# A change to a kernel

A Trainium2 kernel in raw Bass. Each change is traced through the code before it is run; then its result is given, and at the end why.

## The inputs

From the reference program:

~~~python
D_MODEL = 1024
BATCH = 1
SEQ = 256
DEPTH = 1
MOBA_HEADS = 8
MOBA_HEAD_DIM = 64
MOBA_BLOCK = 256
MOBA_TOPK = 3
MOBA_Q_CHUNK = 32
GLA_HEADS = 4
GLA_DK = D_MODEL // 2 // GLA_HEADS
GLA_DV = D_MODEL // GLA_HEADS
GLA_GATE_RANK = 16
GLA_GATE_TAU = 16.0
GLA_CHUNK = 64
T5_BUCKETS = 32
T5_MAX_DIST = 128
D_FF = 4 * D_MODEL
EPS = 1e-6
MOBA_WIDTH = MOBA_HEADS * MOBA_HEAD_DIM
GLA_K_WIDTH = GLA_HEADS * GLA_DK
GLA_V_WIDTH = GLA_HEADS * GLA_DV
IN_SPLIT_SIZES = (MOBA_WIDTH, MOBA_WIDTH, MOBA_WIDTH,
                  GLA_K_WIDTH, GLA_K_WIDTH, GLA_V_WIDTH, GLA_GATE_RANK, GLA_V_WIDTH,
                  D_MODEL, D_MODEL)
IN_SPLIT_POINTS = tuple(sum(IN_SPLIT_SIZES[:i + 1]) for i in range(len(IN_SPLIT_SIZES) - 1))
D_IN = sum(IN_SPLIT_SIZES)
DEPTH_2 = 2
N_EVEN = (DEPTH_2 + 1) // 2
N_ODD = DEPTH_2 // 2
RMS_EPS = 1e-6
LN_EPS = 1e-5
W_A = D_MODEL
CONV_K = 31
A_GROUPS = 8
H_B = 4
DQK_B = D_MODEL // (2 * H_B)
DV_B = D_MODEL // H_B
W_B = H_B * DV_B
def setup_inputs(seed=0):
    out = dict(first_inputs(seed))
    for name, value in second_inputs(seed + 1).items():
        if name != "x":
            out[name + "_2"] = value
    return out
def setup_inputs(seed=0):
    import zlib
    import numpy as np
    out = dict(_drawn_inputs(seed))
    spreads = {}
    factors = {'moba_q_norm_g': 5.94,
     'moba_k_norm_g': 7.471,
     'even_conv_b_2': 3.439,
     'even_gn_b_2': 6.295,
     'even_hn_g_2': 2.911,
     'odd_g_q_2': 8.0,
     'odd_g_kv_2': 4.124}
    for name, (base, spread) in spreads.items():
        noise = np.random.default_rng([zlib.crc32(name.encode()), seed]).standard_normal(out[name].shape)
        drawn = base * np.exp(spread * noise) if base else spread * noise
        out[name] = jnp.asarray(drawn.astype(out[name].dtype))
    for name, factor in factors.items():
        out[name] = (out[name] * factor).astype(out[name].dtype)
    return out
~~~

## The kernel

This version passes the check below. Parts that the changes do not touch are left out, as marked.

~~~python
import math
from contextlib import ExitStack
import concourse.bass as bass
from concourse import mybir
F32 = mybir.dt.float32
F32R = mybir.dt.float32r
I32 = mybir.dt.int32
ALU = mybir.AluOpType
ACT = mybir.ActivationFunctionType
AX = mybir.AxisListType
P = 128
TOK = 256
NT = TOK // P
D = 1024
FF = 4096
NEG = -1e30
UNIT = 1024
RAW, SPLIT = 4, 5
# ... lines 19 to 23 left out
VEC_ROWS = {}
VEC_LOADS = [("gbias", "gla_gate_bias"), ("gout", "gla_out_norm_g"), ("norm2", "norm2_g"),
             ("epre", "even_g_pre_2"), ("hn", "even_hn_g_2"), ("opre", "odd_g_pre_2"),
             ("gq", "odd_g_q_2"), ("gkv", "odd_g_kv_2")]
def vec_plan(named):
    at = 0
    for name, n in named:
        VEC_ROWS[name] = (at, n)
        at += n
    return at
VECS = vec_plan([("gbias", 4), ("gout", 2), ("norm2", 8), ("mq", 1), ("mk", 1),
                 ("epre", 8), ("hn", 8), ("opre", 8), ("gq", 3), ("gkv", 2)])
def program(nc, A, out):
    ctx = ExitStack()
    with ctx:
# ... lines 39 to 41 left out
        def sem(name):
            if name not in sems:
                sems[name] = ctx.enter_context(nc.semaphore(name))
            return sems[name]
        w_in, e_in, o_in = A["w_in"][0], A["even_w_in_2"][0], A["odd_w_in_2"][0]
        CH, UN, CI = [], [], {}
        def chunk(name, w, n0, nn, kts, acts, part=None):
            if name not in CI:
                CI[name] = len(CH)
                CH.append(dict(name=name, nn=nn, kts=kts, acts=acts, units=[], parts=[]))
            ks = part or range(kts)
            per = max(1, UNIT // nn)
            units = []
            k = ks[0]
            while k <= ks[-1]:
                nk = 1 if len(UN) < 8 else min(per, ks[-1] + 1 - k)
                units.append(len(UN))
                UN.append((w, k, nk, n0, nn))
# ... lines 60 to 62 left out
        def chunk_heads(name, w, h0, kts, acts, per):
            CI[name] = len(CH)
            units = [len(UN) + i for i in range(4 // per)]
            for i in range(4 // per):
                UN.append((w, 0, kts, P * (h0 + per * i), P * per))
            CH.append(dict(name=name, nn=512, kts=kts, acts=acts, units=units, parts=[units]))
        for name, n0 in [("mq", 0), ("mk", 512), ("mv", 1024)]:
            chunk(name, w_in, n0, 512, 8, "n1")
        chunk("glow", w_in, 3328, 272, 8, "n1")
        for name, n0 in [("gq", 1536), ("gk", 2048), ("gv0", 2560), ("gv1", 3072),
                         ("go0", 3600), ("go1", 4112), ("gm0", 4624), ("gm1", 5136),
                         ("gg0", 5648), ("gg1", 6160)]:
            chunk(name, w_in, n0, 256 if name == "gv1" else 512, 8, "n1")
        for n in range(2):
            chunk(f"bm{n}", A["w_branch_moba"][0], 512 * n, 512, 4, "ym")
            chunk(f"bg{n}", A["w_branch_gla"][0], 512 * n, 512, 8, "yg")
        for part in (range(0, 4), range(4, 8)):
            for n in range(2):
                chunk(f"wo{n}", A["w_out"][0], 512 * n, 512, 8, "mix", part)
        for n in range(8):
            chunk(f"up{n}", A["w_up"][0], 512 * n, 512, 8, "n2")
        for n in range(2):
            chunk(f"dn{n}", A["w_down"][0], 512 * n, 512, 32, "u")
        if STAGES >= 2:
            for name, n0 in [("ea0", 0), ("eg", 6912), ("eb0", 1024), ("ea1", 512), ("eb1", 1536), ("eq", 3072), ("ek", 3584),
                             ("ev0", 4096), ("ev1", 4608), ("eo0", 5120), ("ew0", 6144), ("eo1", 5632),
                             ("ew1", 6656), ("ez0", 2048), ("ez1", 2560)]:
                chunk(name, e_in, n0, {"eg": 272, "ew1": 256}.get(name, 512), 8, "en")
            for part in (range(8, 16), range(0, 8)):
                for n in range(2):
                    chunk(f"ey{n}", A["even_w_out_2"][0], 512 * n, 512, 16, "ey", part)
        if STAGES >= 3:
            ukv, uq = A["odd_w_ukv_2"][0], A["odd_w_uq_2"][0]
# ... lines 96 to 110 left out
            chunk("ofd", A["odd_w_fd_2"][0], 0, 512, 4, "fr")
            for part in (range(8, 12), range(0, 8)):
                for n in range(2):
                    chunk(f"oy{n}", A["odd_w_out_2"][0], 512 * n, 512, 12, "oy", part)
# ... lines 115 to 119 left out
        AUX += [("glT",), ("qk0", 0), ("qk0", 1)] + [("qk1", p, i) for i in range(2) for p in range(2)]
# ... lines 121 to 143 left out
        raw = [sb(f"raw{i}", [P, UNIT]) for i in range(RAW)]
# ... lines 145 to 148 left out
        raw += [XN[:, i // 2, 512 * (i % 2):512 * (i % 2) + 512] for i in range(4)]
# ... lines 150 to 153 left out
        n1g_in, n1g = sb("n1g_in", [P, P]), sb("n1g", [P, 8])
        vec_in, vec = sb("vec_in", [P, P]), sb("vec", [P, P])
# ... lines 156 to 159 left out
        junk = sb("junk", [P, D])
        acc = [ctx.enter_context(nc.psum_tensor(f"acc{i}", [P, 512], F32)) for i in range(4)]
        aux = [ctx.enter_context(nc.psum_tensor(f"aux{i}", [P, 512], F32)) for i in range(4)]
        def gain(name, k):
            r = VEC_ROWS[name][0] + k
# ... lines 165 to 177 left out
        gup = sb("gup", [96, 512], F32R, c=c1g)
# ... lines 179 to 182 left out
        glT = sb("glT", [96, TOK], F32R, c=c1)
        gup_in = sb("gup_in", [96, 512], c=c1)
# ... lines 185 to 192 left out
                    ap.rearrange("p a b c -> p (a b c)") if len(ap.shape) == 4 else \
                    ap.rearrange("p a b c d -> p (a b c d)")
            return ap
        P0 = PR[:, 0:1024].rearrange("p (h s) -> p h s", h=8)
# ... lines 197 to 203 stand in the diff
        KI = flat(QKN[:, 1]).rearrange("p (h c) -> p h c", h=4)
        BK, BQ = QKT[:, 0, :, 0:P], QKT[:, 0, :, P:TOK]
        GX = flat(QKT[:, 1, 0:2]).rearrange("p (h c) -> p h c", h=4)
        OG = PR[:, 0:2048].rearrange("p (t n) -> p t n", t=2)
# ... lines 208 to 219 left out
        if STAGES >= 2:
# ... lines 221 to 260 left out
            def spectrum(b, w):
                return SOB[:, b, 512 * w:512 * w + 512] if b < 2 else junk[:, 512 * w:512 * w + 512]
# ... lines 263 to 306 left out
        def bank(key):
            return aux[PLACE[key] % 4]
# ... lines 309 to 311 left out
        def aux_free(ins, key):
            ins.then_inc(sem(f"aux_free{PLACE[key] % 4}"), 1)
# ... lines 314 to 316 left out
        def aux_done(e, key):
# ... lines 318 to 321 left out
            e.wait_ge(sem(f"aux_free{i % 4}"), i // 4 + 1)
# ... lines 323 to 327 left out
        def acc_of(c, t):
            return acc[2 * (CI[c] % 2) + t][:, 0:CH[CI[c]]["nn"]]
# ... lines 330 to 333 left out
        def joined_bank(e, n, m):
# ... lines 335 to 338 left out
            return bank(("up", n, m - 2))
# ... lines 340 to 346 left out
        def lo_wait(e, u):
            if u in BY_POOL:
                e.wait_ge(sem("lo_done_pool"), BY_POOL.index(u) + 1)
# ... lines 350 to 353 left out
        def lo_part(e, u):
            e.wait_ge(sem("hi_done"), u + 1)
            return e.tensor_tensor(w_view(wlo[u % SPLIT], u), w_view(raw[slot(u)], u),
                                   w_view(whi[u % SPLIT], u).bitcast(F32), ALU.subtract)
        def loads_by(u):
            return sum(UN[v][2] if len(UN[v][0].shape) == 3 else 1 for v in range(u + 1) if slot(v) == slot(u))
        def w_view(buf, u):
            _, _, nk, _, nn = UN[u]
            return buf[:, 0:nk * nn]
# ... lines 363 to 366 left out
        def act_tile(name, k):
# ... lines 368 to 380 left out
                key = ("on", k // 2)
            if name == "n1" and k < 2:
                key = ("n1a", k)
            hi, lo, o = WHERE[name]
# ... lines 385 to 391 stand in the diff
        def _(sp):
            def load_input(n):
                cs = (slice(0, P), slice(P, 2 * P), slice(2 * P, 512), slice(512, 1024))[n]
# ... lines 395 to 403 stand in the diff
                if len(w.shape) == 2:
                    dst = dst.rearrange("p (k n) -> p k n", k=nk)
                    src = w[k * P:(k + nk) * P, n0:n0 + nn].rearrange("(k p) n -> p k n", p=P)
                else:
                    d = w.shape[2]
                    dst = dst.rearrange("p (k h d) -> p k h d", k=nk, d=d)
                    for i in range(nk - 1):
                        sp.dma_start(dst[:, i], w[(k + i) * P:(k + i + 1) * P, n0 // d:(n0 + nn) // d]
                                     ).then_inc(sem(f"raw_in{slot(u)}"), 16)
                    dst, src = dst[:, nk - 1], w[(k + nk - 1) * P:(k + nk) * P, n0 // d:(n0 + nn) // d]
                sp.dma_start(dst, src).then_inc(sem(f"raw_in{slot(u)}"), 16)
            for i, (t, cs) in enumerate([(0, cs) for cs in OUT_PARTS[0]] + [(1, cs) for cs in OUT_PARTS[1]]):
                if i != 3:
                    sp.wait_ge(sem("h_out"), 4 + i + 1)
                    sp.dma_start(out[0, t * P:(t + 1) * P, cs], H[:, t, cs]).then_inc(sem("stored"), 16)
            sp.wait_ge(sem("stored"), 16 * 5)
        @block.gpsimd
        def _(pool):
            chain = Chain(pool, "pool_chain")
            pool.memset(n1g_in[:, :], 0.0).then_inc(sem("n1g_zero"), 1)
            pool.memset(vec_in[:, :], 0.0).then_inc(sem("vec_zero"), 1)
# ... lines 425 to 430 left out
            pool.dma_start(t5x[0:32, :], A["t5_bias"]).then_inc(sem("t5_in"), 16)
            pool.dma_start(onehot, A["onehot"]).then_inc(sem("t5_in"), 16)
            chain(pool.memset(gup_in[:, :], 0.0))
            for a in range(3):
                pool.dma_start(gup_in[32 * a:32 * a + 16, :], A["gla_gate_up"][0]).then_inc(sem("gup_in"), 16)
# ... lines 436 to 441 stand in the diff
            pool.dma_start(A["skew"][:, 0], bias_rows).then_inc(sem("bias_out"), 16)
            pool.wait_ge(sem("bias_out"), 16)
            for a in range(2):
                src = bass.AP(tensor=A["skew"].tensor, offset=A["skew"].offset + 512 * P * a,
                              ap=[[1, P], [1024 * P, 4], [1, TOK]])
# ... lines 447 to 454 stand in the diff
                pool.affine_select(out=GA[:, t], in_=GA[:, t], compare_op=ALU.is_ge, fill=0.0, base=0,
                                   pattern=[[0, 4], [1, P]], channel_multiplier=-1).then_inc(sem("ga_masked"), 1)
            if STAGES >= 2:
# ... lines 458 to 460 left out
                rows = A["dft_s"].rearrange("n (a c) -> n a c", a=2)
                pool.memset(TAPS, 0.0)
                chain(pool.memset(FW, 0.0))
                for g in range(3):
                    pool.dma_start(SOB[TAP_ROWS[g], 0, :], A["even_conv_w_2"][0]).then_inc(sem("wcv_in"), 16)
# ... lines 466 to 469 left out
                odd = A["dft_s"].rearrange("(f two) (a c) -> f two a c", two=2, a=2)
# ... lines 471 to 474 left out
                pool.dma_start(gbias[:, :], A["even_b_gate_2"][0].partition_broadcast(P)).then_inc(sem("gbias_in"), 16)
                pool.dma_start(cvb[:, :], A["even_conv_b_2"][0].partition_broadcast(P)).then_inc(sem("cvb_in"), 16)
# ... lines 477 to 482 left out
                pool.dma_start(gng[:, :], A["even_gn_g_2"][0].partition_broadcast(P)).then_inc(sem("gn_in"), 16)
                pool.dma_start(gnb[:, :], A["even_gn_b_2"][0].partition_broadcast(P)).then_inc(sem("gn_in"), 16)
# ... lines 485 to 492 left out
                pool.dma_start(A["skew"][0, 0:4], flat(RM)).then_inc(sem("rm_out"), 16)
                pool.wait_ge(sem("rm_out"), 16)
                rows = bass.AP(tensor=A["skew"].tensor, offset=A["skew"].offset, ap=[[0, P], [512, 4], [1, 512]])
# ... lines 496 to 505 left out
                pool.dma_start(post_g, A["even_g_post_2"][0].partition_broadcast(P)).then_inc(sem("post_in"), 16)
            if STAGES >= 3:
                pool.wait_ge(sem("h_out"), 4)
                pool.dma_start(pos_i[:, :], A["positions_2"][0].rearrange("(t p) -> p t", p=P),
                               allow_slow_non_contiguous=True).then_inc(sem("pos_in"), 16)
                pool.dma_start(invf[:, :], A["inv_freq"].partition_broadcast(P)).then_inc(sem("pos_in"), 16)
                pool.dma_start(dft_s[:, :], A["dft_s"].rearrange("(t p) n -> p t n", p=P)).then_inc(sem("dft_in"), 16)
                pool.dma_start(dft_c[:, :], A["dft_c"].rearrange("a p n -> p a n")).then_inc(sem("dft_in"), 16)
                pool.dma_start(post2[:, :], A["odd_g_post_2"][0].partition_broadcast(P)).then_inc(sem("post_in"), 16)
        @block.scalar
        def _(act):
# ... lines 517 to 519 left out
            def use(tables):
                if loaded[0] != tables:
                    act.preload_act_table_set(tables)
                    loaded[0] = tables
            def pump(c, ahead=SPLIT - 1):
                last = min(CH[CI[c]]["units"][-1] + ahead, len(UN) - 1)
                while at[0] <= last:
                    u = at[0]
                    act.wait_ge(sem(f"raw_in{slot(u)}"), 16 * loads_by(u))
                    if u >= SPLIT:
                        act.wait_ge(sem("units_used"), u - SPLIT + 1)
                    act.activation(w_view(whi[u % SPLIT], u), w_view(raw[slot(u)], u), ACT.Copy
                                   ).then_inc(sem("hi_done"), 1)
                    at[0] += 1
            def split_hi(name, ks, g=None):
                for j in range(ks[0] // 2, (ks[-1] + 2) // 2):
                    key = ("tr", name, j)
                    aux_wait(act, key)
                    for i in range(min(2, ks[-1] + 1 - 2 * j)):
                        hi = act_tile(name, 2 * j + i)[0]
                        if g is None:
                            ins = act.activation(hi, halves(key)[:, i], ACT.Copy)
                        else:
                            ins = act.activation(hi, halves(key)[:, i], ACT.Copy, scale=g(2 * j + i))
                    ins.then_inc(sem("hi_split"), 1)
            def rstd(ap, n, eps=0):
                use("natural_log_exp_and_others")
                chain(act.activation(ap, ap, ACT.Ln, scale=1.0 / n, bias=epsc[0:ap.shape[0], eps:eps + 1]))
                return act.activation(ap, ap, ACT.Exp, scale=-0.5)
            def norm_stats(i, before):
                for t in range(NT):
                    before(t)
                    chain(act.activation(junk[:, :], H[:, t], ACT.Square, accum_out=stat[:, 2 * i + t:2 * i + t + 1]))
# ... lines 553 to 555 left out
                return stat[:, 2 * i + t:2 * i + t + 1]
            TABLES = {ACT.Sigmoid: "sigmoid_and_others", ACT.Silu: "silu_and_others"}
            def copy_out(c, dst, t, func=ACT.Copy, scale=1.0):
                if func in TABLES:
# ... lines 560 to 576 stand in the diff
            for k in range(2):
                aux_wait(act, ("n1a", k))
                act.activation(a_hi[:, k], bank(("n1a", k))[:, 0:TOK], ACT.Copy, scale=n1g[:, k:k + 1]
                               ).then_inc(sem("first_hi"), 1)
            pump("mq", -6)
            pump("mq", -5)
            split_hi("n1", range(2, 4), lambda k: n1g[:, k:k + 1])
            pump("mq", -4)
# ... lines 585 to 592 stand in the diff
                pump(c)
                for t in range(NT):
                    acc_wait(act, c, t)
                    act.activation(QKN[:, w, t], acc_of(c, t), ACT.Square, scale=rms(0, t)).then_inc(sem("q_square"), 1)
# ... lines 597 to 603 left out
            for t in range(NT):
                acc_wait(act, "glow", t)
                act.activation(GV[:, t, 768:1024], acc_of("glow", t)[:, 0:256], ACT.Copy, scale=rms(0, t))
                acc_free(act.activation(gl[:, t].rearrange("p (a r) -> p a r", a=3)[:, :, 0:16],
                                        acc_of("glow", t)[:, 256:272].unsqueeze(1).to_broadcast([P, 3, 16]),
                                        ACT.Copy, scale=rms(0, t)), "glow")
            pump("gq")
# ... lines 611 to 618 stand in the diff
                    ins = act.activation(PX[:, h], PX[:, h], ACT.Exp, bias=pst[:, 0, t, h:h + 1],
                                         accum_out=pst[:, 1, t, h:h + 1])
                ins.then_inc(sem("p_exp"), 1)
                if t == 0:
# ... lines 623 to 643 left out
            def probabilities_out(n0, n1):
                for i in range(n0, n1):
                    q0 = TURNED_Q[i]
                    if i < 2:
                        dst, src = PTQ[:, q0:q0 + 4, 0, ::-1], bank(("pt", i))[:, :].rearrange("p (q k) -> p q k", q=4)
                    else:
                        dst, src = PTQ[:, q0:q0 + 2, 1:3, ::-1], bank(("pt", i))[:, :].rearrange("p (q b k) -> p q b k", q=2, b=2)
                    aux_wait(act, ("pt", i))
                    aux_free(act.activation(dst, src, ACT.Copy), ("pt", i))
# ... lines 653 to 662 left out
            for i, dst in enumerate((flat(GA[:, 0]), flat(GA[:, 1]), flat(GX))):
                aux_wait(act, ("ga", i))
                aux_free(act.activation(dst, bank(("ga", i))[:, :], ACT.Copy), ("ga", i))
# ... lines 666 to 669 left out
            for t in range(NT):
                for i in range(2):
                    aux_wait(act, ("o", t, i))
                    aux_free(act.activation(OG[:, t, 512 * i:512 * i + 512], bank(("o", t, i))[:, :], ACT.Copy),
                             ("o", t, i))
                    aux_done(act, ("o", t, i))
                    for h in (2 * i, 2 * i + 1):
                        ins = act.activation(junk[:, 256 * h:256 * h + 256], OG[:, t, 256 * h:256 * h + 256], ACT.Square,
# ... lines 678 to 695 left out
            use("natural_log_exp_and_others")
# ... lines 697 to 702 left out
            for n in range(9):
                if n < 8:
# ... lines 705 to 707 left out
                    for m in (2, 3, 0, 1) if n else ():
# ... lines 709 to 712 left out
                        act.activation(RB[:, m], joined_bank(act, n, m)[:, TOK:2 * TOK], ACT.Copy).then_inc(sem("up_half"), 1)
                if n >= 1:
                    for j in (2 * n - 2, 2 * n - 1):
                        act.wait_ge(sem("squared"), j + 1)
                        act.activation(flat(u_pair(j)[0]), RL[:, (n - 1) % 2, j % 2], ACT.Copy).then_inc(sem("u_hi"), 1)
            pump("dn0")
            if STAGES >= 2:
                act.wait_ge(sem("wcv_in"), 96)
                act.activation(fw[:, :], FW[:, 1::2], ACT.Copy).then_inc(sem("taps_hi"), 1)
                act.activation(taps[:, :], TAPS, ACT.Copy).then_inc(sem("taps_hi"), 1)
                pump("dn1", -5)
                for n in range(2):
                    key, cs = ("ws", n), slice(512 * n, 512 * n + 512)
                    aux_wait(act, key)
                    act.activation(WS[0:64, 0, cs], bank(key)[0:64, :], ACT.Copy, scale=64.0)
                    act.activation(SOB[64:128, 0, cs], bank(key)[64:128, :], ACT.Copy, scale=64.0)
                    aux_free(act.activation(WS[64:128, 1, cs], bank(key)[64:128, :], ACT.Copy, scale=-64.0), key)
            pump("dn1", 3)
            if STAGES >= 2:
                def squares(c, i, n, t):
                    acc_wait(act, f"{c}{n}", t)
                    act.activation(junk[:, 512 * t:512 * t + 512], acc_of(f"{c}{n}", t), ACT.Square,
# ... lines 735 to 748 left out
                use("natural_log_exp_and_others")
# ... lines 750 to 758 left out
                for t in range(NT):
                    acc_wait(act, "eg", t)
                    act.activation(EZB[:, t], acc_of("eg", t)[:, 0:256], ACT.Copy, scale=rms(2, t)
                                   ).then_inc(sem("zb_copied"), 1)
                pump("eb0")
                use("natural_log_exp_and_others")
                aux_wait(act, ("gat", 1))
                chain(act.activation(flat(RX), bank(("gat", 1))[0:4, :], ACT.Abs))
# ... lines 767 to 771 left out
                def middle_rows(n):
# ... lines 773 to 775 left out
                    for t, own, other in ((0, slice(0, 64), slice(64, P)), (1, slice(64, P), slice(0, 64))):
                        act.wait_ge(sem("u_gated"), 2 * n + t + 1)
                        act.activation(block_rows(1, n)[own], AV[other, t, cs], ACT.Copy).then_inc(sem("u_middle"), 1)
# ... lines 779 to 781 left out
                def channels_out(c, w):
                    for b in range(2):
                        acc_wait(act, c, b)
                        acc_free(act.activation(EQT[:, w, 2 * b:2 * b + 2], acc_of(c, b).rearrange("p (k t) -> p k t", k=2),
                                                ACT.Copy, scale=(1.0, 128.0 ** -0.5)[w]), c)
                def spectra_out(n):
# ... lines 788 to 790 left out
                    for b in BLOCK_ORDER:
                        key = ("fx", n, b)
                        aux_wait(act, key)
                        aux_free(act.activation(spectrum(b, 0), bank(key)[:, :], ACT.Copy), key)
# ... lines 795 to 801 left out
                use("natural_log_exp_and_others")
# ... lines 803 to 820 left out
                def conv_silu(i):
                    use("silu_and_others")
# ... lines 823 to 826 left out
                def numerators(h):
                    act.wait_ge(sem("den"), h + 1)
                    for t in range(NT):
                        aux_free(act.activation(HM[:, t, 256 * h:256 * h + 256], bank(("num", h, 0, t))[:, 0:256],
                                                ACT.Copy, scale=den[:, h, 0, t:t + 1]), ("num", h, 0, t))
                def out_gate(n):
# ... lines 833 to 836 left out
                    for t in range(NT):
# ... lines 838 to 843 left out
                        else:
                            use(TABLES[ACT.Silu])
# ... lines 846 to 862 left out
                for h in range(4):
                    for t in range(NT):
                        ins = act.activation(junk[:, 256 * (2 * (h % 2) + t):256 * (2 * (h % 2) + t) + 256],
# ... lines 866 to 882 left out
                use("natural_log_exp_and_others")
# ... lines 884 to 890 left out
            if STAGES >= 3:
                def tile_hi(t, js):
                    ts = slice(P * t, P * t + P)
                    for j in js:
                        aux_wait(act, ("on", t, j))
                        for i in range(2):
                            k = 2 * j + i
                            ins = act.activation(a_hi[:, k, ts], bank(("on", t, j))[:, P * i:P * i + P], ACT.Copy,
# ... lines 899 to 902 left out
                pump("ey1", 4)
                tile_hi(0, range(2, 4))
                row_scale(1)
                pump("ey1", 5)
# ... lines 907 to 919 stand in the diff
                            act.activation(KR0[:, t], acc_of(c, t)[:, 256:320], ACT.Copy, scale=rms(3, t)
                                           ).then_inc(sem("kr_copied"), 1)
                        ins = act.activation(junk[:, 512 * t:512 * t + n], acc_of(c, t)[:, 0:n], ACT.Square,
                                             scale=rms(3, t), accum_out=cst[:, w, t:t + 1])
# ... lines 924 to 926 left out
                    for t in range(NT):
                        ins = act.activation(cst[:, w, t:t + 1], cst[:, w, t:t + 1], ACT.Copy, scale=rms(3, t))
                    chain(ins)
                    for t in range(NT):
                        acc_free(act.activation(XN[:, t, 384 * w:384 * w + n], acc_of(c, t)[:, 0:n], ACT.Copy,
# ... lines 932 to 941 left out
                def heads_turned(c, dst, h0, scale):
                    pump(c)
                    for b in range(2):
                        acc_wait(act, c, b)
                        act.activation(dst[:, h0 + 2 * b:h0 + 2 * b + 2],
                                       acc_of(c, b).rearrange("p (h t) -> p h t", h=2), ACT.Copy, scale=scale
                                       ).then_inc(sem("heads_hi"), 1)
                gate("oz0", lambda t: SZC[:, t, 0:512])
                for g in range(4):
                    aux_wait(act, ("dft", g))
                    aux_free(act.activation(ZT[:, TOK * g:TOK * g + TOK], bank(("dft", g))[:, 0:TOK], ACT.Copy), ("dft", g))
                pump("ov0")
                pump("ov1", 2)
                for j in range(2):
                    aux_wait(act, ("tr", "fr", j))
                    act.activation(flat(FAB[:, 2 * j:2 * j + 2]), bank(("tr", "fr", j))[:, :], ACT.Copy
                                   ).then_inc(sem("f_parts"), 1)
                for j in range(2):
                    act.wait_ge(sem("f_rows"), j + 1)
                    for k in (2 * j, 2 * j + 1):
                        ins = act.activation(act_tile("fr", k)[0], FR[:, k], ACT.Copy)
# ... lines 963 to 971 left out
                for t in range(NT):
                    act.wait_ge(sem("qr_ready"), t + 1)
                    act.activation(QRS[:, t, :, 0], QR[:, t].rearrange("p (h f) -> p h f", h=8), ACT.Copy,
                                   scale=192.0 ** -0.5).then_inc(sem("qr_hi"), 1)
                gate("ozd", lambda t: YD[:, t])
                for j in range(4):
                    aux_wait(act, ("qrT", j))
                    aux_free(act.activation(QRT[:, 2 * j:2 * j + 2], halves(("qrT", j)), ACT.Copy), ("qrT", j))
                pump("ofd")
                use("natural_log_exp_and_others")
                def exponentials(h):
# ... lines 983 to 987 left out
                    aux_free(ins, ("os", h))
                def turned(h):
                    aux_wait(act, ("opt", h))
                    aux_free(act.activation(flat(OPT[h % 3]), bank(("opt", h))[:, :], ACT.Copy), ("opt", h))
# ... lines 992 to 1004 left out
                use("natural_log_exp_and_others")
                for t in range(NT):
                    acc_wait(act, "oy0", t)
                    act.activation(junk[:, 512 * t:512 * t + 512], acc_of("oy0", t), ACT.Square,
# ... lines 1009 to 1012 left out
                for t in range(NT):
                    acc_wait(act, "oy1", t)
                    act.activation(junk[:, 512 * t:512 * t + 512], acc_of("oy1", t), ACT.Square,
# ... lines 1016 to 1024 left out
        def _(dve):
            chain = Chain(dve, "dve_chain")
            at = [0]
            def pump(c, ahead=SPLIT - 1, between=None):
                last = min(CH[CI[c]]["units"][-1] + ahead, len(UN) - 1)
                while at[0] <= last:
                    u = at[0]
                    at[0] += 1
                    if u not in BY_POOL:
                        lo_part(dve, u).then_inc(sem("lo_done"), 1)
                        if between:
                            between()
            def split_lo(name, ks, g=None):
                for j in range(ks[0] // 2, (ks[-1] + 2) // 2):
# ... lines 1039 to 1041 left out
                    for i in range(min(2, ks[-1] + 1 - 2 * j)):
                        hi, lo, _ = act_tile(name, 2 * j + i)
                        if g is None:
                            ins = dve.tensor_tensor(lo, halves(key)[:, i], hi.bitcast(F32), ALU.subtract)
                        else:
                            ins = dve.scalar_tensor_tensor(out=lo, in0=halves(key)[:, i], scalar=g(2 * j + i),
                                                           in1=hi.bitcast(F32), op0=ALU.mult, op1=ALU.subtract)
                    aux_free(ins, key)
# ... lines 1050 to 1063 left out
            aux_free(dve.tensor_copy(n1g[:, :], bank(("n1g",))[:, 0:8]), ("n1g",))
            pump("mq", -7)
            for k in range(2):
# ... lines 1067 to 1069 left out
                aux_free(dve.scalar_tensor_tensor(out=a_lo[:, k], in0=bank(key)[:, 0:TOK], scalar=n1g[:, k:k + 1],
                                                  in1=a_hi[:, k].bitcast(F32), op0=ALU.mult, op1=ALU.subtract), key)
            pump("mq", -6)
            pump("mq", -5)
            split_lo("n1", range(2, 4), lambda k: n1g[:, k:k + 1])
            pump("mq", -4)
            split_lo("n1", range(4, 6), lambda k: n1g[:, k:k + 1])
            pump("mq", -3)
            split_lo("n1", range(6, 8), lambda k: n1g[:, k:k + 1])
            pump("mq", 0)
            for w, c in enumerate(("mq", "mk")):
                pump(c)
                if w == 0:
                    aux_wait(dve, ("vec",))
                    aux_free(dve.tensor_copy(vec[:, :], bank(("vec",))[:, 0:P]), ("vec",))
                    dve.wait_ge(sem("t5_in"), 32)
                    chain(dve.tensor_copy(t5p[:, 0], t5x[:, :]))
                    dve.tensor_tensor(t5p[:, 1], t5x[:, :], t5p[:, 0].bitcast(F32), ALU.subtract).then_inc(sem("t5_split"), 1)
                else:
                    aux_wait(dve, ("bias",))
                    dve.wait_ge(sem("rstd"), 1)
                    aux_free(dve.tensor_copy(bias_rows, bank(("bias",))[0:8, :]), ("bias",))
# ... lines 1092 to 1103 left out
            for w in range(2):
                for j in range(2):
# ... lines 1106 to 1108 left out
                    src = bank(key)[:, :].rearrange("p (k q) -> p k q", k=4)
                    aux_free(dve.tensor_scalar(dst[:, :, ::-1] if w == 0 else dst, src, gain(("mq", "mk")[w], 0),
# ... lines 1111 to 1113 left out
            for p in range(2):
                key = ("qk0", p)
                aux_wait(dve, key)
                aux_free(dve.tensor_tensor(P0[:, 4 * p:4 * p + 4], bank(key)[:, :].rearrange("p (h s) -> p h s", h=4),
# ... lines 1118 to 1121 left out
            for i in range(2):
                for p in range(2):
# ... lines 1124 to 1126 left out
                    aux_free(dve.tensor_tensor(P1[:, hs], halves(key), B1[:, hs], ALU.add), key)
# ... lines 1128 to 1154 left out
            dve.tensor_tensor(even, even, flat(bl[:, :, :]).rearrange("p (c a) -> p c a", a=2)[:, :, 0:1].to_broadcast([P, 8, 64]),
                              ALU.subtract).then_inc(sem("g_cum"), 1)
# ... lines 1157 to 1477 left out
            if STAGES >= 3:
# ... lines 1479 to 1559 left out
                for j in range(2):
                    key = ("tr", "fr", j)
                    dve.wait_ge(sem("hi_split"), SPLITS[key] + 1)
                    for k in (2 * j, 2 * j + 1):
                        hi, lo, _ = act_tile("fr", k)
                        ins = dve.tensor_tensor(lo, FR[:, k], hi.bitcast(F32), ALU.subtract)
                    aux_free(ins, key)
                def heads_lo(c, i, hi, lo, h0, scale):
                    for b in range(2):
                        hs = slice(h0 + 2 * b, h0 + 2 * b + 2)
                        dve.wait_ge(sem("heads_hi"), 2 * i + b + 1)
                        acc_free(dve.scalar_tensor_tensor(out=lo[:, hs], in0=acc_of(c, b).rearrange("p (h t) -> p h t", h=2),
                                                          scalar=scale, in1=hi[:, hs].bitcast(F32),
                                                          op0=ALU.mult, op1=ALU.subtract), c)
# ... lines 1574 to 1587 left out
                for t in range(NT):
                    dve.wait_ge(sem("qr_hi"), t + 1)
                    dve.scalar_tensor_tensor(out=QRS[:, t, :, 1], in0=QR[:, t].rearrange("p (h f) -> p h f", h=8),
                                             scalar=192.0 ** -0.5, in1=QRS[:, t, :, 0].bitcast(F32),
                                             op0=ALU.mult, op1=ALU.subtract).then_inc(sem("qr_lo"), 1)
# ... lines 1593 to 1601 left out
                def heads_out(p):
                    key = ("opv", p)
                    aux_wait(dve, key)
                    for h in (2 * p, 2 * p + 1):
                        for t in range(NT):
                            b = bank(key)[:, :].rearrange("p (h t d) -> p h t d", h=2, t=2)[:, h % 2, t]
# ... lines 1608 to 1610 left out
                    aux_free(ins, key)
# ... lines 1612 to 1640 left out
        def _(pe):
            done = [0]
            def product(c, n0=0, n1=None, tiles=range(NT)):
                i, ch = CI[c], CH[CI[c]]
                if i >= 2 and n0 == 0:
                    pe.wait_ge(sem(f"acc_free{i % 2}"), 2 * (i // 2))
                seen = None
                for u in ch["units"][n0:n1]:
# ... lines 1649 to 1651 left out
                    _, k0, nk, _, nn = UN[u]
# ... lines 1653 to 1673 left out
            def product_heads(c):
# ... lines 1675 to 1678 left out
                for j, u in enumerate(ch["units"]):
                    assert u == done[0]
                    done[0] += 1
                    _, _, nk, _, nn = UN[u]
# ... lines 1683 to 1685 left out
                    for m in range(nn // P):
                        h, cs = nn // P * j + m, slice(P * m, P * m + P)
                        o = acc[2 * (i % 2) + h // 2][:, TOK * (h % 2):TOK * (h % 2) + TOK]
                        for k in range(nk):
                            ah, al, _ = act_tile(ch["acts"], k)
# ... lines 1691 to 1696 left out
            def product_turned(c, n0=0, n1=None):
                i, ch = CI[c], CH[CI[c]]
                if n0 == 0:
                    pe.wait_ge(sem(f"acc_free{i % 2}"), 2 * (i // 2))
                for u in ch["units"][n0:n1]:
                    assert u == done[0]
                    done[0] += 1
                    _, k0, nk, _, nn = UN[u]
# ... lines 1705 to 1708 left out
                    for m in range(4):
                        cs = slice(P * m, P * m + P)
                        o = acc[2 * (i % 2) + m // 2][:, TOK * (m % 2):TOK * (m % 2) + TOK]
                        for k in range(nk):
                            ah, al, _ = act_tile(ch["acts"], k0 + k)
# ... lines 1714 to 1720 left out
            def product_joined(n):
# ... lines 1722 to 1725 left out
                for u in ch["units"]:
                    assert u == done[0]
                    done[0] += 1
                    _, k0, nk, _, nn = UN[u]
# ... lines 1730 to 1745 left out
            def take(key):
# ... lines 1747 to 1749 left out
                if i >= 4:
                    pe.wait_ge(sem(f"aux_free{i % 4}"), i // 4)
# ... lines 1752 to 1754 left out
            def idle_turns(b, n):
                for _ in range(n):
# ... lines 1757 to 1770 left out
            for _ in range(3):
# ... lines 1772 to 1774 left out
            pe.wait_ge(sem("n1g_in"), 16)
            b = take(("n1g",))
            give(pe.transpose(b[:, 0:P], n1g_in[:, :], ident[:, :]), ("n1g",))
# ... lines 1778 to 1785 left out
            product("mq", 0, 1)
            pe.wait_ge(sem("x_in2"), 16)
            turn("n1", range(2, 4), cols(H))
            product("mq", 1, 2)
# ... lines 1790 to 1797 stand in the diff
            pe.wait_ge(sem("t5_split"), 1)
            b = take(("bias",))
            pe.wait_ge(sem("onehot"), 1)
            pe.matmul(b[0:8, :], t5p[:, 0], ONEHOT, start=True, stop=False)
            give(pe.matmul(b[0:8, :], t5p[:, 1], ONEHOT, start=False, stop=True), ("bias",))
            product("mv")
            for w, c in enumerate(("mq", "mk")):
# ... lines 1805 to 1818 left out
            b = take(("glT",))
            for t in range(NT):
                ins = pe.transpose(b[0:96, P * t:P * t + P], gl[:, t], ident[:, :])
            give(ins, ("glT",))
# ... lines 1823 to 1839 left out
            for p in range(2):
                b = take(("qk1", p, 1))
                for r in range(2):
                    last = logits(b[:, TOK * r:TOK * r + TOK], p, 2 + r, 1, TOK)
# ... lines 1844 to 1850 stand in the diff
                    h = 2 * j + i
                    ins = pe.matmul(b[:, TOK * i:TOK * i + TOK], gup[:, P * h:P * h + P], glT[:, :], start=True, stop=True)
                give(ins, ("gz", j))
            product("gv0")
            def turn_probabilities(n0, n1):
                for i in range(n0, n1):
# ... lines 1857 to 2203 left out
def kernel(**inputs):
# ... lines 2205 to 2210 left out
    A = {name: nc.dram_tensor("in_" + name, a.shape, mybir.dt.from_np(a.dtype), kind="ExternalInput").ap()
         for name, a in arrays.items()}
    A["skew"] = nc.dram_tensor("skew", (8, P, 512), F32, kind="Internal").ap()
# ... lines 2214 to 2217 left out
~~~

## The check

Each version is built for the chip and then run in the instruction-level simulator with its race detector on. The run must end, and the outputs must be finite and agree with the reference within bounds. A version can fail by a data race, a semaphore race, a deadlock, NaN or inf, wrong values, a read of memory that it has not written, or a refusal by the build. The simulator fills memory that was never written with NaN and refuses most reads of bytes that still belong to an earlier tile.

## Change 1, to the kernel above

~~~diff
--- before.py
+++ after.py
@@ -197,7 +197,7 @@
         P1 = PR[:, 1024:3072].rearrange("p (h s) -> p h s", h=8)
         T1, T2, T3, T4 = T[:, 0], T[:, 1], T[:, 2], T[:, 3]
         bias_rows = junk[0:8, 0:512]
-        glF = junk[0:64, 512:768]
+        glF = junk[0:96, 512:768]
         onehot = flat(GQK[0:33, 0, 0:1])
         ONEHOT = flat(b_hi[0:33, 0:2])
         QD = flat(QKN[:, 0]).rearrange("p (h c) -> p h c", h=4)
@@ -385,7 +385,6 @@
             return hi[:, o + k], lo[:, o + k], key
         def halves(key):
             return bank(key)[:, :].rearrange("p (k t) -> p k t", k=2)
-        X_BEFORE = (1, 2, 4)
         OUT_PARTS = ((slice(0, 512), slice(512, 1024)), (slice(0, 512), slice(512, 832), slice(832, 1024)))
         block = ctx.enter_context(nc.Block())
         @block.sync
@@ -395,9 +394,15 @@
                 sp.dma_start(H[:, :, cs], A["x"][0].rearrange("(t p) d -> p t d", p=P)[:, :, cs]
                              ).then_inc(sem(f"x_in{n}"), 16)
             load_input(0)
+            sp.wait_ge(sem("n1g_zero"), 1)
+            sp.dma_start(n1g_in[0:8, :], A["norm1_g"][0].rearrange("(r c) -> r c", c=P)).then_inc(sem("n1g_in"), 16)
+            for n in range(1, 3):
+                load_input(n)
             for u, (w, k, nk, n0, nn) in enumerate(UN):
-                if u in X_BEFORE:
-                    load_input(X_BEFORE.index(u) + 1)
+                if u < 3:
+                    continue
+                if u == 4:
+                    load_input(3)
                 if u >= 8:
                     lo_wait(sp, u - RAW if u >= 8 + RAW else u - 8)
                 dst = raw[slot(u)][:, 0:nk * nn]
@@ -436,6 +441,10 @@
             for name, key in VEC_LOADS[0::2]:
                 r, n = VEC_ROWS[name]
                 pool.dma_start(vec_in[r:r + n, :], A[key][0].rearrange("(r c) -> r c", c=P)).then_inc(sem("vec_in_pool"), 16)
+            for name, key in (("mq", "moba_q_norm_g"), ("mk", "moba_k_norm_g")):
+                r = VEC_ROWS[name][0]
+                for i in range(2):
+                    pool.dma_start(vec_in[r:r + 1, 64 * i:64 * i + 64], A[key]).then_inc(sem("vec_in_pool"), 16)
             pool.wait_ge(sem("t5_in"), 32)
             pool.tensor_copy(ONEHOT, onehot).then_inc(sem("onehot"), 1)
             aux_done(pool, ("bias",))
@@ -447,8 +456,9 @@
                 pool.dma_start(B1[:, 4 * a:4 * a + 4], src).then_inc(sem("bias_in"), 16)
             pool.wait_ge(sem("gup_in"), 48)
             chain(pool.tensor_copy(gup[:, :], gup_in[:, :]))
-            pool.tensor_tensor(gup[64:96, :], gup_in[64:96, :], gup[64:96, :].bitcast(F32), ALU.subtract).then_inc(sem("gate_lo"), 1)
+            chain(pool.tensor_tensor(gup[64:96, :], gup_in[64:96, :], gup[64:96, :].bitcast(F32), ALU.subtract))
             aux_done(pool, ("glT",))
+            chain(pool.tensor_copy(glT[:, :], glF))
             pool.tensor_tensor(glT[32:64, :], glF[32:64, :], glT[32:64, :].bitcast(F32), ALU.subtract).then_inc(sem("gate_lo"), 1)
             for t in range(NT):
                 aux_done(pool, ("ga", t))
@@ -560,17 +570,14 @@
                     use(TABLES[func])
                 acc_wait(act, c, t)
                 acc_free(act.activation(dst, acc_of(c, t), func, scale=scale), c)
-            act.wait_ge(sem("n1g_zero"), 1)
-            act.dma_start(n1g_in[0:8, :], A["norm1_g"][0].rearrange("(r c) -> r c", c=P)).then_inc(sem("n1g_in"), 16)
+            for u in range(3):
+                w, k, _, n0, nn = UN[u]
+                act.dma_start(raw[u][:, 0:nn], w[k * P:k * P + P, n0:n0 + nn]).then_inc(sem(f"raw_in{u}"), 16)
             use("natural_log_exp_and_others")
             act.wait_ge(sem("vec_zero"), 1)
             for name, key in VEC_LOADS[1::2]:
                 r, n = VEC_ROWS[name]
                 act.dma_start(vec_in[r:r + n, :], A[key][0].rearrange("(r c) -> r c", c=P)).then_inc(sem("vec_in"), 16)
-            for name, key in (("mq", "moba_q_norm_g"), ("mk", "moba_k_norm_g")):
-                r = VEC_ROWS[name][0]
-                for i in range(2):
-                    act.dma_start(vec_in[r:r + 1, 64 * i:64 * i + 64], A[key]).then_inc(sem("vec_in"), 16)
             act.wait_ge(sem("consts"), 1)
             aux_done(act, ("n1g",))
             pump("mq", -7)
@@ -585,8 +592,8 @@
             split_hi("n1", range(4, 6), lambda k: n1g[:, k:k + 1])
             pump("mq", -3)
             split_hi("n1", range(6, 8), lambda k: n1g[:, k:k + 1])
-            pump("mq", 0)
-            for n in range(3):
+            pump("mq", 1)
+            for n in range(4):
                 act.wait_ge(sem(f"x_in{n}"), 16)
             norm_stats(0, lambda t: None)
             for w, c in enumerate(("mq", "mk")):
@@ -611,8 +618,7 @@
             for t in range(NT):
                 copy_out("gq", GQK[:, 0, t], t, scale=rms(0, t))
             aux_wait(act, ("glT",))
-            act.activation(glF[32:64, :], bank(("glT",))[32:64, 0:TOK], ACT.Copy)
-            aux_free(act.activation(glT[:, :], bank(("glT",))[0:96, 0:TOK], ACT.Copy), ("glT",))
+            aux_free(act.activation(glF, bank(("glT",))[0:96, 0:TOK], ACT.Copy), ("glT",))
             for t, PX in enumerate((P0, P1)):
                 act.wait_ge(sem("p_max"), t + 1)
                 for h in range(8):
@@ -907,13 +913,15 @@
                 tile_hi(1, range(4))
                 norm_stats(3, lambda t: act.wait_ge(sem("h_out"), 4))
                 for w, (c, n) in enumerate((("oq", 384), ("okv", 256))):
-                    pump(c)
+                    pump(c, 3)
                     if w == 1:
                         act.wait_ge(sem("angles"), 1)
                         use("trig_and_small")
                         act.activation(trig[:, :].rearrange("p a t f -> p (a t f)"),
                                        turns[:, :].rearrange("p a t f -> p (a t f)"), ACT.Sin
                                        ).then_inc(sem("sines"), 1)
+                        use("natural_log_exp_and_others")
+                    pump(c)
                     for t in range(NT):
                         acc_wait(act, c, t)
                         if w == 1:
@@ -1790,8 +1798,8 @@
             pe.wait_ge(sem("x_in3"), 16)
             turn("n1", range(4, 8), cols(H))
             product("mq", 2, 8)
-            pe.wait_ge(sem("vec_in"), 16 * (len(VEC_LOADS[1::2]) + 4))
-            pe.wait_ge(sem("vec_in_pool"), 16 * len(VEC_LOADS[0::2]))
+            pe.wait_ge(sem("vec_in"), 16 * len(VEC_LOADS[1::2]))
+            pe.wait_ge(sem("vec_in_pool"), 16 * (len(VEC_LOADS[0::2]) + 4))
             b = take(("vec",))
             give(pe.transpose(b[:, 0:P], vec_in[:, :], ident[:, :]), ("vec",))
             product("mk")
@@ -1844,7 +1852,7 @@
                 give(last, ("qk1", p, 1))
             product("gk")
             aux_done(pe, ("glT",))
-            pe.wait_ge(sem("gate_lo"), 2)
+            pe.wait_ge(sem("gate_lo"), 1)
             for j in range(2):
                 b = take(("gz", j))
                 for i in range(2):
~~~

### Trace

1. Hunks in order.
 - `glF` grows from `junk[0:64, 512:768]` to `junk[0:96, 512:768]`.
 - `X_BEFORE` goes.
 - SP issues x part 0, waits `n1g_zero`, loads `n1g_in`, then x parts 1 and 2; it skips units 0..2 and issues x part 3 at u == 4.
 - Pool takes the four `moba_*_norm_g` loads, on `vec_in_pool`.
 - Pool chains the `gup` subtraction, then copies `glF` to `glT`; `gate_lo` now counts once.
 - ACT loads units 0..2 into `raw[0..2]` and loses the n1g and moba loads.
 - ACT runs `pump("mq", 1)` and waits x_in0..3 before `norm_stats`.
 - ACT writes only `glF` from the glT bank.
 - Stage 3 splits the pump around the sine and selects a table set earlier.
 - PE's waits on `vec_in`, `vec_in_pool` and `gate_lo` change.

2. Units 0..2. Chunk "mq" is created first with kts = 8, nn = 512, and `nk = 1 if len(UN) < 8`, so units 0..7 are single k tiles of the 2-D `w_in`. Unit 0 is `w_in[0:128, 0:512]`, unit 2 is `w_in[256:384, 0:512]`. Each destination `raw[u][:, 0:512]` fits in 1024 columns. `pump` waits `raw_in{slot(u)}` at `16 * loads_by(u)`; SP's rule for u >= 8 (`u - 8`, then `u - RAW`) agrees with eight initial slots in order, so units 0..2 have slots 0..2 and need 16. One DMA each gives 16.

3. Can two queues' increments of `raw_in0` confuse that wait? The ACT-issued DMA gives the first 16. SP's next DMA on the slot, unit 8, follows `lo_wait(sp, 0)`. The lo part of unit 0 waits `hi_done` 1, which ACT gives only after passing `raw_in0 >= 16`. The second increment therefore cannot meet the first wait, and unit 8's overwrite follows both reads of raw[0]. The Trainium skill's DMA page warns that two in-flight DMAs sharing a semaphore can mix counts; here they are never in flight together.

4. n1g and x. Pool's memset of `n1g_in` raises `n1g_zero`; SP waits 1, then writes rows 0:8; PE waits `n1g_in` 16. PE thus sees both zeros and gains. Pool reaches that memset without needing SP, so SP cannot stall there. x parts 0, 1, 2 come from SP before any of its units, and part 3 before unit 4. `norm_stats` reads all 1024 columns of H, and ACT now waits on all four parts. Each `x_in{n}` has one DMA of 16.

5. vec counts. `VEC_LOADS` has 8 entries. Slice 1::2 has 4, so `vec_in` ends at 64, and PE waits 64. Slice 0::2 has 4, plus 2 names × 2 halves = 4, so `vec_in_pool` ends at 128, and PE waits 16 × 8 = 128. Rows: gbias 0..3, gout 4..5, norm2 6..13, mq 14, mk 15. The new rows 14 and 15 overlap no other load. Is the zeroing of `vec_in` ordered before these DMAs? They follow Pool's own loads into the same memset region; whichever line separates memset and loads (lines 425 to 430 are left out) precedes the new ones as well. Pool issues them without waiting on PE, so PE's wait is fed.

6. `pump("mq", 1)` reaches unit 8. ACT needs `raw_in0 >= 32` and `units_used >= 8 - 5 + 1 = 4`. The load needs unit 0's lo part. The count needs PE through unit 3, whose activations k = 0..3 come from ACT's and DVE's splits, already ahead of this point in both streams. PE's turn of k = 4..7 precedes `product("mq", 2, 8)`, and its ACT splits also come before this pump; DVE's `split_lo` 4..8 comes before its `pump("mq", 0)`. Nothing here needs `norm_stats`. No cycle results, and the later `pump("mq")` simply continues from unit 9.

7. The gate path. ACT writes `glF` (96 partitions, 256 columns) from `bank(("glT",))[0:96, 0:TOK]` and frees the bank. Pool's `aux_done(("glT",))` waits for that free, which fires on completion of the ACT instruction. Pool copies SBUF to SBUF, so the rule that GpSimd cannot touch PSUM holds. The output is F32R, as in Pool's copy to `gup`. The subtraction then rewrites rows 32:64, reading `glF` and `glT`; the preceding copy is inside `chain`, which supplies the same-engine wait that read needs.

8. Does `gate_lo >= 1` cover `gup`? The old code had two increments, one for each subtraction. Now the `gup` subtraction sits in `chain` before the glT work, and the only increment comes from the last subtraction. PE at 1 is therefore behind `gup`, `glT` rows 0:32 and 64:96 (the chained copy), and rows 32:64. A wait for 2 no longer exists in the printed lines.

9. Does the larger `glF` collide in `junk`? `bias_rows` is columns 0:512; `glF` is 512:768, disjoint. The earlier writer of those columns is `norm_stats` on ACT itself, chained. The next printed writer is the Square over `junk[:, 256 * h ...]`, after ACT waits `("o", t, i)` from PE; PE gives those after passing `gate_lo`, hence after Pool's reads. Rows 0:32 and 64:96 are last read by the copy, even earlier than rows 32:64. The overwrite is closed.

10. Stage 3. For "oq" the two pumps together equal one. For "okv", `pump(c, 3)` stops one unit short, then ACT waits `angles`, runs Sin, switches tables and pumps the last unit. Could `angles` need that last unit? If its producer first ran a full okv pump, its lo part would wait on `hi_done` for the withheld unit, closing a cycle. The producer lies in left-out lines (1479 to 1559 hold DVE's stage 3), so the printed text shows no such order. Its data, positions and frequencies, comes from Pool DMAs after `h_out` 4 and does not depend on okv.

11. Tables. After Sin, `natural_log_exp_and_others` is selected; Copy and Square follow. The Trainium skill's ScalarE page says cheap functions such as copy fill every set, and Square already runs in this kernel's `norm_stats` path, whose `rstd` uses this set. The results should not move.

12. Weighing. Semaphore totals match, slots reuse only after their readers, and the glT path stays ordered by `aux_done`, `chain` and `gate_lo`. The riskiest new access is Pool's copy of `glF` into `glT`, closed by `aux_done(pool, ("glT",))` before it and the single `gate_lo` after it. The residual risk is a hang at `angles`, which no printed line establishes. A pass is the forecast.

Verdict before the run: it passes the check (chance of passing: 86 in 100).

### Result

The version passed the check.

## Why change 1 passed

A near version failed with a data race:

~~~text
RaceCondition: Serialization hazard (Pool instruction with Q7 core 0 reading SBUF partitions 64-79 then Pool instruction with Q7 core 4 reading SBUF partitions 64-79): the earlier instruction is Pool instruction #30 and engine Pool is only synchronized with Pool instructions through #29 when the current instruction issues; two Q7 cores both reading, or both writing, the same 16 SBUF partitions at the same time can corrupt data and hang the Pool engine (seen on trn2 hardware). Make the Pool engine wait for the earlier instruction's completion before it issues the current one.
Earlier instruction:
[cut]
~~~

From that version to this one:

~~~diff
--- before.py
+++ after.py
@@ -457,5 +457,5 @@
             pool.wait_ge(sem("gup_in"), 48)
             chain(pool.tensor_copy(gup[:, :], gup_in[:, :]))
-            pool.tensor_tensor(gup[64:96, :], gup_in[64:96, :], gup[64:96, :].bitcast(F32), ALU.subtract).then_inc(sem("gate_lo"), 1)
+            chain(pool.tensor_tensor(gup[64:96, :], gup_in[64:96, :], gup[64:96, :].bitcast(F32), ALU.subtract))
             aux_done(pool, ("glT",))
             chain(pool.tensor_copy(glT[:, :], glF))
@@ -1853,5 +1853,5 @@
             product("gk")
             aux_done(pe, ("glT",))
-            pe.wait_ge(sem("gate_lo"), 2)
+            pe.wait_ge(sem("gate_lo"), 1)
             for j in range(2):
                 b = take(("gz", j))
~~~

The change could most easily have broken in Pool's gate block. There the `gup` subtraction takes partitions 64 to 95, so its Q7 core 0 works on 64-79. The added `chain(pool.tensor_copy(glT[:, :], glF))` starts at partition 0, so its core 4 reads 64-79. `aux_done(pool, ("glT",))` between them waits for ACT's free of the bank, not for Pool's own subtraction. Only `chain(...)` around the subtraction makes Pool wait for it before issuing the copy.

The near version has the same subtraction with `.then_inc(sem("gate_lo"), 1)` instead. Its message names core 0, then core 4, both reading partitions 64-79, with Pool synchronised only through #29. Instruction #30 is likely the subtraction and #29 the chained `gup` copy. The rule, two cores both reading, or both writing, the same 16 partitions, comes from the message; the Trainium skill's GPSIMD page says consecutive Pool instructions are no barrier between cores.

The kernel before the change also left this subtraction unchained. There the next printed Pool compute instruction was the `glT` subtraction on 32 to 63, which shares no partition with 64 to 95. With that subtraction's `gate_lo` increment replaced by `chain`, PE's wait for 1 matches the one remaining `gate_lo` increment.

On a chip. No chip run of this version is shown, and a pass in the simulator leaves that open.

The trace in hindsight. The forecast was right. Step 8 noticed the decisive `chain` but used it only to show that `gate_lo` at 1 covers `gup`; no step compared which Q7 cores touch partitions 64-79.

Step 12 is false: the copy is "closed by `aux_done(pool, ("glT",))` before it and the single `gate_lo` after it". The near version had that `aux_done` and raced; the line that closes the copy against the preceding Pool instruction is the `chain` around the `gup` subtraction.

The other counts recompute: 64, 128, unit 8 and `units_used` 4.

Step 5's memset order, step 6's slot of unit 8 and step 10's producer of `angles` rested on left-out lines. The pass settles the hang doubt at `angles` for the simulator.

To carry over. When a full-height Pool instruction is added after one whose operands start at a higher partition, map each operand's Q7 cores from its own start partition, and check that Pool waits for the earlier instruction even where both only read; a wait on another engine does not supply that unless that engine had itself waited for the earlier instruction, directly or through others.
